# A change to a kernel

A Trainium2 kernel in raw Bass. Each change is traced through the code before it is run; then its result is given, and at the end why.

## The inputs

From the reference program:

~~~python
D_MODEL = 1024
BATCH = 1
SEQ = 256
DEPTH = 1
RET_HEADS = 4
RET_QK_DIM = 64
RET_V_DIM = 128
RET_CHUNK = 128
RET_WIDTH = RET_HEADS * RET_V_DIM
MOBA_HEADS = 8
MOBA_HEAD_DIM = 64
MOBA_WIDTH = MOBA_HEADS * MOBA_HEAD_DIM
MOBA_BLOCK = 256
MOBA_TOPK = 3
MOBA_QBLOCK = 64
REL_BUCKETS = 32
REL_MAX_DIST = 128
D_FF = -(-8 * D_MODEL // (3 * 256)) * 256
MIX_WIDTH = RET_WIDTH + MOBA_WIDTH
IN_COLS = 2 * RET_HEADS * RET_QK_DIM + 2 * RET_WIDTH + 3 * MOBA_WIDTH
EPS = 1e-6
ROPE_BASE = 10000.0
kernel_name = "hybrid_retention_moba_sandwich_block"
_drawn_inputs = setup_inputs
def setup_inputs(seed: int = 0) -> dict:
    key = jax.random.key(seed)
    ks = jax.random.split(key, 12)
    f32 = jnp.float32
    def w(k, shape, fan_in):
        return jax.random.normal(k, shape, f32) * fan_in ** -0.5
    def gain(k):
        return 1.0 + 0.02 * jax.random.normal(k, (DEPTH, D_MODEL), f32)
    return {
        "x": jax.random.normal(ks[0], (BATCH, SEQ, D_MODEL), f32),
        "w_in": w(ks[1], (DEPTH, D_MODEL, IN_COLS), D_MODEL),
        "w_out": w(ks[2], (DEPTH, MIX_WIDTH, D_MODEL), MIX_WIDTH),
        "pre_mix_norm": gain(ks[3]),
        "post_mix_norm": gain(ks[4]),
        "pre_ffn_norm": gain(ks[5]),
        "post_ffn_norm": gain(ks[6]),
        "rel_bias": 0.5 * jax.random.normal(ks[7], (REL_BUCKETS, MOBA_HEADS), f32),
        "w_gate": w(ks[8], (DEPTH, D_MODEL, D_FF), D_MODEL),
        "w_up": w(ks[9], (DEPTH, D_MODEL, D_FF), D_MODEL),
        "w_down": w(ks[10], (DEPTH, D_FF, D_MODEL), D_FF),
    }
def setup_inputs(seed=0):
    import zlib
    import numpy as np
    out = dict(_drawn_inputs(seed))
    spreads = {}
    factors = {'post_mix_norm': 3.484, 'pre_ffn_norm': 3.235, 'post_ffn_norm': 4.753}
    for name, (base, spread) in spreads.items():
        noise = np.random.default_rng([zlib.crc32(name.encode()), seed]).standard_normal(out[name].shape)
        drawn = base * np.exp(spread * noise) if base else spread * noise
        out[name] = __import__('jax').numpy.asarray(drawn.astype(out[name].dtype))
    for name, factor in factors.items():
        out[name] = (out[name] * factor).astype(out[name].dtype)
    return out
~~~

## The kernel

This version passes the check below. Parts that the changes do not touch are left out, as marked.

~~~python
import math
from contextlib import ExitStack
import numpy as np
import concourse.bass as bass
from concourse import mybir
F32 = mybir.dt.float32
F32R = mybir.dt.float32r
BF16 = mybir.dt.bfloat16
ALU = mybir.AluOpType
ACT = mybir.ActivationFunctionType
AX_X = mybir.AxisListType.X
P = 128
D = 1024
S = 256
NT = S // P
NK = D // P
RH, RD, RV = 4, 64, 128
MH, MD = 8, 64
MB = MH * MD // P
IN_COLS = 2 * RH * RD + 2 * RH * RV + 3 * MH * MD
DFF = -(-8 * D // (3 * 256)) * 256
EPS = 1e-6
BUCKETS, MAX_DIST = 32, 128
CW = 512
UNIT = 1024
RQK_COL, RV_COL, RG_COL, MQ_COL, MK_COL, MV_COL = range(6)
ORDER = [MQ_COL, MK_COL, MV_COL, RQK_COL, RV_COL, RG_COL]
NG = IN_COLS // CW
UPG = NK * CW // UNIT
KPU = UNIT // CW
N_IN = NG * UPG
# ... lines 32 to 44 stand in the diff
LO_UNITS = {16: [], 17: [21], 18: [22], 19: [23, 24]}
MASKED = 1e30
REV = 2 * P + S // 2
Q_T, K_T, S0, RQK_T = 6, 9, 10, 18
PT_LAG, PV_LAG = 2, 3
RS_SLOT = {19: [0], 20: [1, 2], 21: [3]}
# ... lines 51 to 56 stand in the diff
def hybrid_layer(nc, xt, x, g_post_mix, g_pre_ffn, g_post_ffn, rel_bias,
                 w_in, w_out, w_gu, w_dn, ident_c, rope_c, decay_c, bucket_c, bias_row, out):
    with ExitStack() as ctx:
        def sb(name, shape, dt=F32, scope=ctx):
            return scope.enter_context(nc.sbuf_tensor(name, shape, dt))
        def sem(name):
            return ctx.enter_context(nc.semaphore(name))
        raw = sb("raw", [P, RAW, UNIT])
        w_hi = sb("w_hi", [P, RING, UNIT], F32R)
        w_lo = sb("w_lo", [P, RING, UNIT], F32R)
        a_hi = sb("a_hi", [P, NK, S], F32R)
        a_lo = sb("a_lo", [P, NK, S], F32R)
        m_hi = sb("m_hi", [P, NK, S], F32R)
        m_lo = sb("m_lo", [P, NK, S], F32R)
        xs = sb("xs", [P, NT, D])
        xg = sb("xg", [P, NT, D])
        gm = sb("gm", [P, D])
        gp = sb("gp", [P, D])
# ... lines 75 to 84 stand in the diff
        RET_ = 4
        FACTORS = [(what, t) for what in (X_, RET_, MIX_, X1_, F_) for t in range(NT)]
        with ExitStack() as attn:
            v = sb("v", [P, NT, CW], scope=attn)
            rv = sb("rv", [P, NT, CW], scope=attn)
            decay = sb("decay", [P, RH, 3 * P], scope=attn)
            rope = sb("rope", [P, NT, 3, RD // 2], scope=attn)
# ... lines 92 to 103 left out
            with ExitStack() as late:
# ... lines 105 to 108 left out
                with ExitStack() as mid:
                    bias = sb("bias", [P, MH, S], scope=mid)
                    qT = sb("qT", [P, MB, S], scope=mid)
                    kT = sb("kT", [P, MB, S], scope=mid)
                    pr = sb("pr", [P, 3, 3 * P], scope=mid)
                    pT = sb("pT", [P, 2, 3 * P], scope=mid)
                with ExitStack() as tail:
                    ret = sb("ret", [P, NT, CW], scope=tail)
                    gate = sb("gate", [P, NT, CW], scope=tail)
                    mix = sb("mix", [P, NT, D], scope=tail)
# ... lines 119 to 129 stand in the diff
        bank67 = ctx.enter_context(nc.psum_tensor("bank67", [P, 2, CW], F32))
        pj = [bank01, bank23]
        wk = bank45
        po = bank67
        ro = bank01
        pm = [bank67, bank23]
# ... lines 136 to 141 stand in the diff
        warmed = sem("warmed")
        zeros_ready = sem("zeros_ready")
        hi_half = sem("hi_half")
        lo_half = sem("lo_half")
        hi_ready = sem("hi_ready")
        lo_ready = sem("lo_ready")
        w_used = sem("w_used")
        d_used = sem("d_used")
        xt_loaded = [sem(f"xt_loaded{i}") for i in range(NK // KPU)]
# ... lines 151 to 155 left out
        ident_loaded = sem("ident_loaded")
# ... lines 157 to 206 left out
        mixg_ready = sem("mixg_ready")
        mixn_ready = sem("mixn_ready")
        x1_ready = sem("x1_ready")
        gu_done = sem("gu_done")
        sil_ready = [sem(f"sil_ready{t}") for t in range(NT)]
        hid_ready = [sem(f"hid_ready{t}") for t in range(NT)]
# ... lines 213 to 230 stand in the diff
            return xT[:, NK + k * S:NK + (k + 1) * S]
        def wait_x_block(eng, k):
            if k == 0:
# ... lines 234 to 241 stand in the diff
            if t == 0:
                eng.wait_ge(proj_done, group + 1)
            else:
                eng.wait_ge(w_used, UPG * (group + 1))
        def wait_mixer(eng, t, c):
            if (t, c) == (1, 1):
# ... lines 248 to 270 stand in the diff
            for n in range(N_IN):
                if 5 <= n < 5 + NT:
                    sp.dma_start(xs[:, n - 5, :], x[(n - 5) * P:(n - 4) * P, :]).then_inc(x_loaded[n - 5], 16)
                if n == 6:
                    sp.dma_start(ident[:, :], ident_c).then_inc(ident_loaded, 16)
                if n < HALVED:
                    for i in range(KPU):
                        sp.dma_start(raw[:, n, i * CW:(i + 1) * CW], w_in[n][:, i * CW:(i + 1) * CW]
                                     ).then_inc(raw_half[n] if i == 0 else raw_loaded[n], 16)
                        if n == 0:
                            load_x(i, i + 1, xt_first if i == 0 else xt_loaded[0])
                        elif i == 0:
# ... lines 283 to 291 stand in the diff
                    sp.dma_start(decay[:, :, :], decay_c).then_inc(decay_loaded, 16)
                if n == 16:
                    sp.dma_start(gp[:, :], g_pre_ffn.broadcast_to([P, D])).then_inc(gp_loaded, 16)
                if n == 18:
                    sp.dma_start(gm[:, :], g_post_mix.broadcast_to([P, D])).then_inc(gm_loaded, 16)
# ... lines 297 to 318 stand in the diff
                    sp.dma_start(out[t * P:(t + 1) * P, c * CW:(c + 1) * CW],
                                 res[:, t, c * CW:(c + 1) * CW]).then_inc(out_stored, 16)
            sp.wait_ge(out_stored, 16 * 2 * NT)
        @block.gpsimd
        def _(pool):
            def factor(i):
                what, t = FACTORS[i]
                src = rms4[:, t, :] if what == RET_ else va[:, what, t:t + 1]
                dst = rs4[:, t, :] if what == RET_ else rstd[:, what, t:t + 1]
                pool.wait_ge(var_ready, i + 1)
                pool.tensor_tensor(dst, src, half[:, 0:src.shape[1]], ALU.pow).then_inc(rstd_ready, 1)
            pool.memset(rel[BUCKETS:BUCKETS + 1, :], 1.0).then_inc(rel_one, 1)
# ... lines 331 to 336 stand in the diff
            pool.dma_start(bias_row, brow[:, :]).then_inc(brow_stored, 16)
            for i in range(NT):
                factor(i)
            pool.wait_ge(brow_stored, 16)
            pool.wait_ge(x_lo, NK)
            pool.dma_start(bias[:, :, :], bass.AP(bias_row.tensor, 0, [[1, P], [REV, MH], [1, S]])
# ... lines 343 to 345 left out
            for t in range(NT):
                pool.wait_ge(x_loaded[t], 16)
                pool.tensor_tensor(xg[:, t, :], xs[:, t, :], gp[:, :], ALU.mult).then_inc(xg_ready, 1)
            pool.wait_ge(xg_ready, NT)
            pool.tensor_tensor(gp[:, :], gm[:, :], gp[:, :], ALU.mult).then_inc(xg_ready, 1)
# ... lines 351 to 353 left out
            for t in range(NT):
                for c in range(2):
                    cols = slice(c * CW, (c + 1) * CW)
                    pool.wait_ge(mixn_ready, 2 * t + c + 1)
                    pool.tensor_tensor(xs[:, t, cols], xs[:, t, cols], mix[:, t, cols], ALU.add
                                       ).then_inc(x1_ready, 1)
                factor(FACTORS.index((X1_, t)))
            for t in range(NT):
                factor(FACTORS.index((F_, t)))
        @block.scalar
        def _(act):
            def hi_in(n):
                wait_raw(act, n)
                if n >= RING:
# ... lines 368 to 378 stand in the diff
            for i in range(NK // KPU):
                for k in range(KPU * i, KPU * (i + 1)):
                    if i < HALVED:
                        cols = slice(k % KPU * CW, (k % KPU + 1) * CW)
                        if k % KPU == 0:
                            act.wait_ge(raw_half[i], 16)
                        else:
                            wait_raw(act, i)
                        act.activation(w_hi[:, i, cols], raw[:, i, cols], ACT.Copy
                                       ).then_inc(hi_half if k % KPU == 0 else hi_ready, 1)
                    wait_x_block(act, k)
                    act.activation(a_hi[:, k, :], x_block(k), ACT.Copy, scale=gain(k)).then_inc(x_hi, 1)
# ... lines 391 to 393 left out
            def rows_out(dst, group, scale, done):
                for t in range(NT):
                    wait_projection(act, group, t)
                    act.activation(dst[:, t, :], pj[group % 2][:, t, :], ACT.Copy,
                                   scale=scale(t)).then_inc(done, 1)
            def turned_out(dst, src, turned, done, order=lambda ap: ap):
                for t in range(NT):
                    act.wait_ge(turned, t + 1)
# ... lines 402 to 406 left out
            for u in range(N_IN):
# ... lines 408 to 419 left out
                if u == 0:
                    act.wait_ge(brow_done, 1)
                    act.activation(brow[:, :], wk[0:MH, 0, 0:REV], ACT.Copy).then_inc(brow_ready, 1)
                if u < NT:
                    act.wait_ge(w_used, 1)
# ... lines 425 to 449 left out
            for t in range(NT):
                wait_projection(act, NG - 1, t)
                act.activation(gate[:, t, :], pj[1][:, t, :], ACT.Silu, scale=r_x(t)).then_inc(gate_ready, 1)
# ... lines 453 to 469 left out
            def x1_squares(t):
                for c in range(2):
                    act.wait_ge(x1_ready, 2 * t + c + 1)
                    squares(X1_, t, c, xs[:, t, c * CW:(c + 1) * CW])
            mixer_squares(0, 0)
            mixer_squares(0, 1)
            mixer_squares(1, 0)
# ... lines 477 to 544 stand in the diff
            def small(ins):
                steps[0] += 1
                ins.then_inc(stat, 1)
                dve.wait_ge(stat, steps[0])
            def lo_in(n):
                dve.wait_ge(hi_ready, n + 1)
                dve.tensor_tensor(w_lo[:, n % RING, :], raw[:, n % RAW, :],
                                  w_hi[:, n % RING, :].bitcast(F32), ALU.subtract).then_inc(lo_ready, 1)
# ... lines 553 to 556 left out
            dve.memset(junk[:, 0:CW // 2], 0.0).then_inc(zeros_ready, 1)
            for i in range(NK // KPU):
                for k in range(KPU * i, KPU * (i + 1)):
                    if i < HALVED:
                        cols = slice(k % KPU * CW, (k % KPU + 1) * CW)
                        dve.wait_ge(hi_half if k % KPU == 0 else hi_ready, i + 1)
                        dve.tensor_tensor(w_lo[:, i, cols], raw[:, i, cols], w_hi[:, i, cols].bitcast(F32),
                                          ALU.subtract).then_inc(lo_half if k % KPU == 0 else lo_ready, 1)
                    wait_x_block(dve, k)
                    dve.wait_ge(x_hi, k + 1)
                    dve.scalar_tensor_tensor(out=a_lo[:, k, :], in0=x_block(k), scalar=gain(k),
                                             in1=a_hi[:, k, :].bitcast(F32), op0=ALU.mult,
                                             op1=ALU.subtract).then_inc(x_lo, 1)
# ... lines 570 to 572 left out
            def rotary(t):
                half = RD // 2
                r = rstd[:, X_, t:t + 1]
                src = pj[1][:, t, :].rearrange("p (n d) -> p n d", d=half)
                halves = pj[1][:, t, :].rearrange("p (n a d) -> p n a d", a=2, d=half)
                turned = rot_b[:, :].rearrange("p (n a d) -> p n a d", a=2, d=half)
# ... lines 579 to 589 left out
            def logits(h):
# ... lines 591 to 593 left out
                for t, (a, b) in enumerate([(0, P), (P, 3 * P)]):
                    ins = dve.tensor_tensor_reduce(out=pr[:, h % 3, a:b], in0=wk[:, 0, a:b],
# ... lines 596 to 599 left out
            for u in range(N_IN):
# ... lines 601 to 641 left out
                if u == MIX_T + 1:
# ... lines 643 to 655 left out
                    for t in range(NT):
                        wait_factor(dve, RET_, t)
                        dve.tensor_tensor(ret[:, t, :].rearrange("p (h e) -> p h e", e=RV),
                                          ro[:, t, :].rearrange("p (h e) -> p h e", e=RV),
                                          rs4[:, t, :].unsqueeze(2).broadcast_to([P, RH, RV]),
                                          ALU.mult).then_inc(ret_ready, 1)
# ... lines 662 to 676 left out
            def scaled(t):
                if t == 0:
                    dve.wait_ge(xg_ready, NT + 1)
                for c in range(2):
                    cols = slice(c * CW, (c + 1) * CW)
# ... lines 682 to 693 left out
                for c in range(2):
                    cols = slice(c * CW, (c + 1) * CW)
                    dve.scalar_tensor_tensor(out=xg[:, t, cols], in0=mix[:, t, cols],
                                             scalar=rstd[:, MIX_, t:t + 1], in1=xg[:, t, cols],
                                             op0=ALU.mult, op1=ALU.add).then_inc(hg_ready, 1)
# ... lines 699 to 704 left out
            def residual(t):
                for c in range(2):
                    cols = slice(c * CW, (c + 1) * CW)
                    dve.scalar_tensor_tensor(out=mix[:, t, cols], in0=pm[t][:, c, :],
                                             scalar=rstd[:, MIX_, t:t + 1], in1=gm[:, cols],
                                             op0=ALU.mult, op1=ALU.mult).then_inc(mixn_ready, 1)
# ... lines 711 to 772 stand in the diff
                    cols = slice(c * CW, (c + 1) * CW)
                    if c == 0:
# ... lines 775 to 782 stand in the diff
                    cols = slice(c * CW, (c + 1) * CW)
                    dve.scalar_tensor_tensor(out=res[:, t, cols], in0=res[:, t, cols],
                                             scalar=rstd[:, F_, t:t + 1], in1=xs[:, t, cols],
                                             op0=ALU.mult, op1=ALU.add).then_inc(res_ready, 1)
        @block.tensor
        def _(pe):
            def product(acc, hi, lo, wh, wl, first, last):
                pe.matmul(acc, hi, wh, start=first, stop=False)
                pe.matmul(acc, hi, wl, start=False, stop=False)
                return pe.matmul(acc, lo, wh, start=False, stop=last)
            def tile(t):
                return slice(t * P, (t + 1) * P)
            def turn(dst, src, blocks, done):
                for b in range(blocks):
                    ins = pe.transpose(dst[:, b * P:(b + 1) * P], src[:, b * P:(b + 1) * P], ident[:, :])
                ins.then_inc(done, 1)
# ... lines 799 to 802 left out
            def first_unit(u):
                for i in range(KPU):
                    k, cols = KPU * u + i, slice(i * CW, (i + 1) * CW)
                    pe.wait_ge(hi_half if i == 0 else hi_ready, u + 1)
# ... lines 807 to 810 left out
                    pe.wait_ge(lo_half if i == 0 else lo_ready, u + 1)
# ... lines 812 to 815 left out
                    for t in range(NT):
                        ins = pe.matmul(pj[0][:, t, :], a_lo[:, k, tile(t)], w_hi[:, u, cols],
                                        start=False, stop=(k == NK - 1))
                        if t == 0 and k == NK - 1:
                            ins.then_inc(proj_done, 1)
                ins.then_inc(w_used, 1)
            def head_rows(h):
                return slice(64 * (h % 2), 64 * (h % 2) + 64)
            for u in range(N_IN):
# ... lines 825 to 827 left out
                else:
                    pe.wait_ge(lo_ready, u + 1)
                for t in range(0 if u < HALVED else NT):
# ... lines 831 to 839 left out
                    for i in range(KPU):
# ... lines 841 to 843 left out
                        ins = product(pj[g % 2][:, t, :], a_hi[:, k, tile(t)], a_lo[:, k, tile(t)],
                                      w_hi[:, u % RING, i * CW:(i + 1) * CW],
                                      w_lo[:, u % RING, i * CW:(i + 1) * CW],
                                      first=(k == 0), last=(k == NK - 1))
# ... lines 848 to 867 left out
                if 0 <= u - S0 < MH:
                    h = u - S0
                    rows, b = head_rows(h), h // 2
# ... lines 871 to 884 left out
                if 0 <= u - (S0 + PV_LAG) < MH:
                    h = u - (S0 + PV_LAG)
                    cols = slice(h * MD, (h + 1) * MD)
# ... lines 888 to 898 left out
                for h in RS_SLOT.get(u, []):
                    rows, b = head_rows(h), h // 2
# ... lines 901 to 909 left out
                    pe.matmul(wk[:, RS_BANK[h], 2 * P:3 * P], rT[rows, 2 + b, tile(1)],
                              rT[rows, b, tile(1)], start=True, stop=True).then_inc(rs_done, 1)
                for h in RPV_SLOT.get(u, []):
                    cols = slice(h * RV, (h + 1) * RV)
# ... lines 914 to 925 left out
            def mixer(t, part, c, between=None):
                for i in range(4 * part, 4 * part + 4):
                    k, n = WOUT_K[i], N_IN + i
                    if t == 0:
                        pe.wait_ge(lo_ready, n + 1)
                    ins = product(pm[t][:, c, :], m_hi[:, k, tile(t)], m_lo[:, k, tile(t)],
                                  w_hi[:, n % RING, c * CW:(c + 1) * CW],
                                  w_lo[:, n % RING, c * CW:(c + 1) * CW],
                                  first=(i == 0), last=(i == N_OUT - 1))
                    if t == 1 and c == 1:
                        ins.then_inc(w_used, 1)
# ... lines 937 to 952 left out
            def turn_scaled(t, c):
                pe.wait_ge(hg_ready, 2 * t + c + 1)
                if t == 1:
                    pe.wait_ge(alo_ready, c + 1)
                turn(ph[:, c, :], xg[:, t, c * CW:(c + 1) * CW], 4, hg_turned)
# ... lines 958 to 977 stand in the diff
                    elif s == GU - 1:
# ... lines 979 to 1029 stand in the diff
                   / np.float32(math.log(MAX_DIST / exact)) * np.float32(BUCKETS - exact)).astype(np.int32)
    return np.where(n < exact, n, np.minimum(far, BUCKETS - 1))
def _constants():
    ident = np.eye(P, dtype=np.float32)
    half = RD // 2
    inv = np.float32(10000.0) ** (-np.arange(half, dtype=np.float32) / np.float32(half))
# ... lines 1036 to 1045 left out
    past = n >= 0
    bucket[_bucket(np.maximum(n, 0))[past], np.arange(REV)[past]] = -1.0
    bucket[BUCKETS, ~past] = MASKED
    return {"ident_c": ident, "rope_c": rope, "decay_c": decay, "bucket_c": bucket}
def _laid_out(i):
    def a(name):
# ... lines 1052 to 1059 stand in the diff
        "x": x,
        "g_post_mix": a("post_mix_norm"),
        "g_pre_ffn": a("pre_ffn_norm"),
        "g_post_ffn": a("post_ffn_norm"),
# ... lines 1064 to 1071 stand in the diff
    from concourse.bass_utils import run_bass_kernel_spmd
    arrays = {k: np.ascontiguousarray(v) for k, v in {**_laid_out(inputs), **_constants()}.items()}
    nc = bacc.Bacc("TRN2", target_bir_lowering=False, num_devices=1)
    args = {k: nc.dram_tensor(f"in_{k}", v.shape, mybir.dt.from_np(v.dtype), kind="ExternalInput").ap()
            for k, v in arrays.items()}
    args["bias_row"] = nc.dram_tensor("bias_row", (MH, REV), F32, kind="Internal").ap()
# ... lines 1078 to 1081 left out
~~~

## The check

Each version is built for the chip and then run in the instruction-level simulator with its race detector on. The run must end, and the outputs must be finite and agree with the reference within bounds. A version can fail by a data race, a semaphore race, a deadlock, NaN or inf, wrong values, a read of memory that it has not written, or a refusal by the build. The simulator fills memory that was never written with NaN and refuses most reads of bytes that still belong to an earlier tile. The race detector takes semaphore waits and drains, with what follows from them, as order. Queue order serves between TensorE's matmuls and transposes, except in the row-tile case below; on another engine it does not order a compute instruction's write after an earlier compute instruction's read, whatever the distance. It also counts as data races, when nothing orders them, two engines on one PSUM bank and 32-partition quadrant, reads included; two matmuls from different row tiles of one tiling mode into one bank and quadrant; and two Pool instructions in which different Q7 cores both read or both write the same 16 partitions, the cores being counted from each operand's start partition. A wait on an engine's compute instruction covers its earlier compute instructions. Most reads of SBUF or PSUM bytes last written under another tensor's name are refused, padding included.

## Change 1, to the kernel above

~~~diff
--- before.py
+++ after.py
@@ -32,13 +32,13 @@
 WOUT_K = [4, 5, 6, 7, 0, 1, 2, 3]
 N_OUT = len(WOUT_K)
 FG = 256
-NF = DFF // FG
 GU = NK * 2 * FG // UNIT
-DN = FG * D // (P * UNIT)
-PER = GU + DN
+FIRST = FG // P
+NB = DFF // P
 RAW = 6
 RING = 8
 DRING = 4
+HBUF = 4
 HALVED = 4
 WARM = 10
 LEAD = 5
@@ -51,6 +51,13 @@
 RS_BANK = [0, 0, 1, 0]
 RPV_SLOT = {21: [0, 1], 22: [2, 3]}
 MIX_T = 22
+BASE = N_IN + N_OUT + GU
+FFN = [("gu", 2 * b + i) for b in (FIRST,) for i in range(2)] + [("dn", b) for b in range(FIRST)]
+for _b in range(FIRST + 1, NB):
+    FFN += [("gu", 2 * _b), ("gu", 2 * _b + 1), ("dn", _b - 1)]
+FFN += [("dn", NB - 1)]
+N_ALL = BASE + len(FFN)
+LEAD_FFN = 6
 def backwards(ap):
     *outer, (step, n) = [list(d) for d in ap.ap]
     return bass.AP(ap.tensor, ap.offset + (n - 1) * step, [*outer, [-step, n]])
@@ -75,10 +82,14 @@
         gf = sb("gf", [P, D])
         junk = sb("junk", [P, CW])
         ident = sb("ident", [P, P])
+        ones = sb("ones", [P, P])
+        diag = sb("diag", [P, NT, P])
+        r_row = sb("r_row", [P, S])
         ms = sb("ms", [P, 4, NT, 2])
         va = sb("va", [P, 4, NT])
         rstd = sb("rstd", [P, 4, NT])
         nq = sb("nq", [P, NT])
+        rf = sb("rf", [P, NT])
         half = sb("half", [P, RH])
         warm = sb("warm", [P, RH])
         X_, MIX_, X1_, F_ = range(4)
@@ -119,11 +130,12 @@
         with ExitStack() as ffn:
             d_hi = sb("d_hi", [P, DRING, UNIT], F32R, scope=ffn)
             d_lo = sb("d_lo", [P, DRING, UNIT], F32R, scope=ffn)
-            h_hi = sb("h_hi", [P, NT, DN, P], F32R, scope=ffn)
-            h_lo = sb("h_lo", [P, NT, DN, P], F32R, scope=ffn)
-            sil = sb("sil", [P, NT, FG], scope=ffn)
-            hid = sb("hid", [P, NT, FG], scope=ffn)
+            h_hi = sb("h_hi", [P, HBUF, S], F32R, scope=ffn)
+            h_lo = sb("h_lo", [P, HBUF, S], F32R, scope=ffn)
             res = sb("res", [P, NT, D], scope=ffn)
+            zed = sb("zed", [P, 2, S], scope=ffn)
+            sil = sb("sil", [P, 2, S], scope=ffn)
+            hid = sb("hid", [P, 2, S], scope=ffn)
         bank01 = ctx.enter_context(nc.psum_tensor("bank01", [P, 2, CW], F32))
         bank23 = ctx.enter_context(nc.psum_tensor("bank23", [P, 2, CW], F32))
         bank45 = ctx.enter_context(nc.psum_tensor("bank45", [P, 2, CW], F32))
@@ -136,6 +148,8 @@
         ph = bank45
         pg = bank01
         pt = bank45
+        pb = [bank01, bank45]
+        pr_row = bank67
         pf = [bank67, bank23]
         raw_half = [sem(f"raw_half{i}") for i in range(HALVED)]
         raw_loaded = [sem(f"raw_loaded{i}") for i in range(RAW)]
@@ -213,18 +227,24 @@
         h_turned = [sem(f"h_turned{t}") for t in range(NT)]
         hhi_ready = [sem(f"hhi_ready{t}") for t in range(NT)]
         hlo_ready = [sem(f"hlo_ready{t}") for t in range(NT)]
-        dn_done = sem("dn_done")
+        ones_ready = sem("ones_ready")
+        diag_ready = sem("diag_ready")
+        row_done = sem("row_done")
+        row_ready = sem("row_ready")
+        rf_ready = sem("rf_ready")
+        z_ready = sem("z_ready")
+        s_ready = sem("s_ready")
+        hb_ready = sem("hb_ready")
+        hbhi_ready = sem("hbhi_ready")
+        hblo_ready = sem("hblo_ready")
         f_done = sem("f_done")
         res_part = sem("res_part")
         res_ready = sem("res_ready")
         out_stored = sem("out_stored")
-        def gu_n(g, s):
-            return N_IN + N_OUT + GU + PER * (g - 1) + s
-        def dn_n(g, j):
-            if isinstance(g, int) and g == NF - 1:
-                return N_IN + N_OUT + GU + PER * g + j
-            return N_IN + N_OUT + GU + PER * g + GU + j
-        assert PER == RAW
+        def unit_n(kind, i):
+            return BASE + FFN.index((kind, i))
+        def w_place(kind, i):
+            return N_IN + N_OUT + (GU if kind == "gu" else 0) + i - (2 * FIRST if kind == "gu" else 0)
         def gain(k):
             return xT[:, k:k + 1]
         def x_block(k):
@@ -234,8 +254,8 @@
                 eng.wait_ge(xt_first, 16)
             elif k == 1 or k % KPU == 0:
                 eng.wait_ge(xt_loaded[k // KPU], 16)
-        def wait_raw(eng, n, rounds=0):
-            eng.wait_ge(raw_loaded[n % RAW], 16 * rounds + 16 * (n // RAW + 1))
+        def wait_raw(eng, n):
+            eng.wait_ge(raw_loaded[n % RAW], 16 * (n // RAW + 1))
         def wait_factor(eng, what, t):
             eng.wait_ge(rstd_ready, FACTORS.index((what, t)) + 1)
         def wait_projection(eng, group, t):
@@ -248,23 +268,18 @@
                 eng.wait_ge(w_used, N_IN + N_OUT)
             else:
                 eng.wait_ge(wm_done, 2 * t + c + 1)
-        def wait_gate_up(eng, g, t):
+        def wait_gate_up(eng, t):
             if t == 0:
-                eng.wait_ge(gu_done, g + 1)
+                eng.wait_ge(gu_done, 1)
             else:
-                eng.wait_ge(w_used, GU * g + (N_IN + N_OUT + GU))
-        def wait_down(eng, g, t):
-            if t == 0:
-                eng.wait_ge(dn_done, g + 1)
-            else:
-                eng.wait_ge(d_used, DN * g + DN)
+                eng.wait_ge(w_used, BASE)
         block = ctx.enter_context(nc.Block())
         @block.sync
         def _(sp):
-            def load(n, slot, src):
-                if not (isinstance(n, int) and n < RAW):
+            def load(n, src):
+                if n >= RAW:
                     sp.wait_ge(lo_ready, n - RAW + 1)
-                sp.dma_start(raw[:, slot, :], src).then_inc(raw_loaded[slot], 16)
+                sp.dma_start(raw[:, n % RAW, :], src).then_inc(raw_loaded[n % RAW], 16)
             def load_x(k0, k1, done):
                 a, b = (NK + k0 * S if k0 else 0), NK + k1 * S
                 sp.dma_start(xT[:, a:b], xt[:, a:b]).then_inc(done, 16)
@@ -283,9 +298,9 @@
                             load_x(KPU * n, KPU * (n + 1), xt_loaded[n])
                 elif n < NK // KPU:
                     load_x(KPU * n, KPU * (n + 1), xt_loaded[n])
-                    load(n, n % RAW, w_in[n])
+                    load(n, w_in[n])
                 else:
-                    load(n, n % RAW, w_in[n])
+                    load(n, w_in[n])
                 if n == 12:
                     sp.dma_start(rope[:, :, :, :], rope_c).then_inc(rope_loaded, 16)
                 if n == 15:
@@ -297,22 +312,11 @@
                 if n == 20:
                     sp.dma_start(gf[:, :], g_post_ffn.broadcast_to([P, D])).then_inc(gf_loaded, 16)
             for i in range(N_OUT):
-                load(N_IN + i, (N_IN + i) % RAW, w_out[i])
-            base = N_IN + N_OUT
-            for s in range(GU):
-                load(base + s, (base + s) % RAW, w_gu[s])
-            def group(g, n0):
-                for s in range(GU):
-                    load(gu_n(g, s), (n0 + s) % RAW, w_gu[GU * g + s])
-                for j in range(DN):
-                    load(dn_n(g - 1, j), (n0 + GU + j) % RAW, w_dn[DN * (g - 1) + j])
-            group(1, gu_n(1, 0))
-            group(2, gu_n(2, 0))
-            with sp.Fori(3, NF - 1, 2) as g:
-                group(g, gu_n(3, 0))
-                group(g + 1, gu_n(4, 0))
-            for j in range(DN):
-                load(dn_n(NF - 1, j), dn_n(NF - 1, j) % RAW, w_dn[DN * (NF - 1) + j])
+                load(N_IN + i, w_out[i])
+            for i in range(GU):
+                load(N_IN + N_OUT + i, w_gu[i])
+            for i, (kind, of) in enumerate(FFN):
+                load(BASE + i, w_gu[GU - 2 * FIRST + of] if kind == "gu" else w_dn[of])
             for t in range(NT):
                 for c in range(2):
                     sp.wait_ge(res_ready, 2 * t + c + 1)
@@ -331,6 +335,7 @@
             pool.wait_ge(rel_one, 1)
             pool.memset(half[:, :], -0.5).then_inc(half_ready, 1)
             pool.wait_ge(half_ready, 1)
+            pool.memset(ones[:, :], 1.0).then_inc(ones_ready, 1)
             pool.dma_start(rel[0:BUCKETS, :], rel_bias).then_inc(rel_loaded, 16)
             pool.dma_start(bucket[:, :], bucket_c).then_inc(rel_loaded, 16)
             pool.wait_ge(brow_ready, 1)
@@ -368,11 +373,11 @@
                     act.wait_ge(w_used, n - RING + 1)
                 act.activation(w_hi[:, n % RING, :], raw[:, n % RAW, :], ACT.Copy).then_inc(hi_ready, 1)
             squared = [0]
-            def squares(what, t, c, src):
+            def squares(what, t, c, src, scale=1.0 / math.sqrt(D)):
                 if squared[0]:
                     act.wait_ge(sq_done, squared[0])
                 squared[0] += 1
-                act.activation(junk[:, 0:CW], src, ACT.Square, scale=1.0 / math.sqrt(D),
+                act.activation(junk[:, 0:CW], src, ACT.Square, scale=scale,
                                accum_out=ms[:, what, t, c:c + 1]).then_inc(sq_done, 1)
             act.wait_ge(half_ready, 1)
             act.activation(warm[:, :], half[:, :], ACT.Copy).then_inc(warmed, 1)
@@ -477,68 +482,75 @@
             a_hi_part(0, 0)
             mixer_squares(1, 1)
             a_hi_part(0, 1)
-            def hi_gu(g, s, g0):
-                n0 = gu_n(g0, s)
-                wait_raw(act, n0, g - g0)
-                a0 = N_IN + N_OUT + GU * g0 + s
-                act.wait_ge(w_used, N_IN + N_OUT + GU * g + s - RING + 1)
-                act.activation(w_hi[:, a0 % RING, :], raw[:, n0 % RAW, :], ACT.Copy).then_inc(hi_ready, 1)
-            def hi_dn(g, j, g0):
-                n0 = dn_n(g0, j)
-                wait_raw(act, n0, g - g0)
-                if not (isinstance(g, int) and DN * g + j < DRING):
-                    act.wait_ge(d_used, DN * g + j - DRING + 1)
-                act.activation(d_hi[:, (DN * g0 + j) % DRING, :], raw[:, n0 % RAW, :], ACT.Copy
-                               ).then_inc(hi_ready, 1)
-            def silu(g, t):
-                wait_gate_up(act, g, t)
-                if not (isinstance(g, int) and g == 0):
-                    act.wait_ge(hid_ready[t], g)
+            def hi_ffn(i):
+                kind, of = FFN[i]
+                n = BASE + i
+                wait_raw(act, n)
+                if kind == "gu":
+                    place = w_place(kind, of)
+                    act.wait_ge(w_used, place - RING + 1)
+                    act.activation(w_hi[:, place % RING, :], raw[:, n % RAW, :], ACT.Copy).then_inc(hi_ready, 1)
+                else:
+                    if of >= DRING:
+                        act.wait_ge(d_used, of - DRING + 1)
+                    act.activation(d_hi[:, of % DRING, :], raw[:, n % RAW, :], ACT.Copy).then_inc(hi_ready, 1)
+            def silu_rows(t):
+                wait_gate_up(act, t)
                 act.activation(sil[:, t, :], pg[:, t, 0:FG], ACT.Silu, scale=rstd[:, X1_, t:t + 1]
                                ).then_inc(sil_ready[t], 1)
-            def h_hi_part(g, t):
-                act.wait_ge(h_turned[t], g + 1)
-                if not (isinstance(g, int) and g == 0):
-                    wait_down(act, g - 1, t)
-                act.activation(h_hi[:, t, :, :], pt[:, t, 0:FG].rearrange("p (b i) -> p b i", i=P),
+            def h_hi_rows(t):
+                act.wait_ge(h_turned[t], 1)
+                act.activation(h_hi[:, 0:FIRST, t * P:(t + 1) * P],
+                               pt[:, t, 0:FG].rearrange("p (b i) -> p b i", i=P),
                                ACT.Copy).then_inc(hhi_ready[t], 1)
-            def group(g, g0, more=True):
-                if more:
-                    for s in range(GU - 1):
-                        hi_gu(g + 1, s, g0 + 1)
-                silu(g, 0)
-                h_hi_part(g - 1, 1)
-                if more:
-                    hi_gu(g + 1, GU - 1, g0 + 1)
-                for j in range(DN):
-                    hi_dn(g, j, g0)
-                silu(g, 1)
-                h_hi_part(g, 0)
-            hi_gu(1, 0, 1)
+            def diagonal(t):
+                wait_factor(act, X1_, t)
+                if t == 0:
+                    act.wait_ge(ident_loaded, 16)
+                act.activation(diag[:, t, :], ident[:, :], ACT.Copy, scale=rstd[:, X1_, t:t + 1]
+                               ).then_inc(diag_ready, 1)
+            def silu_block(b):
+                i = b - FIRST
+                act.wait_ge(z_ready, i + 1)
+                if i < 2:
+                    act.wait_ge(hid_ready[i], 1)
+                else:
+                    act.wait_ge(hb_ready, i - 1)
+                act.activation(sil[:, b % 2, :], zed[:, b % 2, :], ACT.Silu).then_inc(s_ready, 1)
+            def h_hi_block(b):
+                act.wait_ge(hb_ready, b - FIRST + 1)
+                if b >= HBUF:
+                    act.wait_ge(d_used, b - HBUF + 1)
+                act.activation(h_hi[:, b % HBUF, :], hid[:, b % 2, :], ACT.Copy).then_inc(hbhi_ready, 1)
+            hi_ffn(0)
             a_hi_part(1, 0)
-            hi_gu(1, 1, 1)
+            hi_ffn(1)
             a_hi_part(1, 1)
             x1_squares(0)
-            hi_gu(1, 2, 1)
-            wait_factor(act, X1_, 0)
-            silu(0, 0)
-            hi_gu(1, 3, 1)
+            hi_ffn(2)
+            diagonal(0)
+            silu_rows(0)
+            hi_ffn(3)
             x1_squares(1)
-            hi_dn(0, 0, 0)
-            wait_factor(act, X1_, 1)
-            silu(0, 1)
-            h_hi_part(0, 0)
-            hi_dn(0, 1, 0)
-            group(1, 1)
-            with act.Fori(2, NF - 2, 2) as g:
-                group(g, 2)
-                group(g + 1, 3)
-            group(NF - 1, NF - 1, more=False)
-            h_hi_part(NF - 1, 1)
+            hi_ffn(4)
+            diagonal(1)
+            silu_rows(1)
+            h_hi_rows(0)
+            hi_ffn(5)
+            h_hi_rows(1)
+            for b in range(FIRST, NB):
+                nxt = LEAD_FFN + 3 * (b - FIRST)
+                silu_block(b)
+                for i in range(nxt, min(nxt + 2, len(FFN))):
+                    hi_ffn(i)
+                h_hi_block(b)
+                for i in range(nxt + 2, min(nxt + 3, len(FFN))):
+                    hi_ffn(i)
+            act.wait_ge(rf_ready, 1)
             for t in range(NT):
                 for c in range(2):
                     act.wait_ge(f_done, 2 * t + c + 1)
-                    squares(F_, t, c, pf[t][:, c, :])
+                    squares(F_, t, c, pf[t][:, c, :], scale=rf[:, t:t + 1])
         @block.vector
         def _(dve):
             steps = [0]
@@ -711,62 +723,77 @@
             dve.wait_ge(gm_loaded, 16)
             scaled(0)
             scaled(1)
-            def lo_gu(g, s, g0):
-                n0 = gu_n(g0, s)
-                slot = (N_IN + N_OUT + GU * g0 + s) % RING
-                dve.wait_ge(hi_ready, gu_n(g, s) + 1)
-                dve.tensor_tensor(w_lo[:, slot, :], raw[:, n0 % RAW, :], w_hi[:, slot, :].bitcast(F32),
+            def lo_ffn(i):
+                kind, of = FFN[i]
+                n = BASE + i
+                dve.wait_ge(hi_ready, n + 1)
+                slot = w_place(kind, of) % RING if kind == "gu" else of % DRING
+                hi, lo = (w_hi, w_lo) if kind == "gu" else (d_hi, d_lo)
+                dve.tensor_tensor(lo[:, slot, :], raw[:, n % RAW, :], hi[:, slot, :].bitcast(F32),
                                   ALU.subtract).then_inc(lo_ready, 1)
-            def lo_dn(g, j, g0):
-                n0 = dn_n(g0, j)
-                slot = (DN * g0 + j) % DRING
-                dve.wait_ge(hi_ready, dn_n(g, j) + 1)
-                dve.tensor_tensor(d_lo[:, slot, :], raw[:, n0 % RAW, :], d_hi[:, slot, :].bitcast(F32),
-                                  ALU.subtract).then_inc(lo_ready, 1)
-            def hidden(g, t):
-                dve.wait_ge(sil_ready[t], g + 1)
-                if not (isinstance(g, int) and g == 0):
-                    dve.wait_ge(h_turned[t], g)
-                dve.scalar_tensor_tensor(out=hid[:, t, :], in0=pg[:, t, FG:2 * FG],
-                                         scalar=rstd[:, X1_, t:t + 1], in1=sil[:, t, :],
-                                         op0=ALU.mult, op1=ALU.mult).then_inc(hid_ready[t], 1)
-            def h_lo_part(g, t):
-                dve.wait_ge(hhi_ready[t], g + 1)
-                dve.tensor_tensor(h_lo[:, t, :, :], pt[:, t, 0:FG].rearrange("p (b i) -> p b i", i=P),
-                                  h_hi[:, t, :, :].bitcast(F32), ALU.subtract).then_inc(hlo_ready[t], 1)
-            def group(g, g0, more=True):
-                if more:
-                    for s in range(GU - 1):
-                        lo_gu(g + 1, s, g0 + 1)
-                hidden(g, 0)
-                h_lo_part(g - 1, 1)
-                if more:
-                    lo_gu(g + 1, GU - 1, g0 + 1)
-                for j in range(DN):
-                    lo_dn(g, j, g0)
-                hidden(g, 1)
-                h_lo_part(g, 0)
+            def hidden_rows(t):
+                dve.wait_ge(sil_ready[t], 1)
+                dve.tensor_tensor(hid[:, t, :], pg[:, t, FG:2 * FG], sil[:, t, :], ALU.mult
+                                  ).then_inc(hid_ready[t], 1)
+            def h_lo_rows(t):
+                dve.wait_ge(hhi_ready[t], 1)
+                dve.tensor_tensor(h_lo[:, 0:FIRST, t * P:(t + 1) * P],
+                                  pt[:, t, 0:FG].rearrange("p (b i) -> p b i", i=P),
+                                  h_hi[:, 0:FIRST, t * P:(t + 1) * P].bitcast(F32), ALU.subtract
+                                  ).then_inc(hlo_ready[t], 1)
+            def z_block(b):
+                i = b - FIRST
+                dve.wait_ge(w_used, w_place("gu", 2 * b) + 1)
+                if i >= 2:
+                    dve.wait_ge(s_ready, i - 1)
+                dve.tensor_tensor(zed[:, b % 2, :], pb[b % 2][:, 0, 0:S], r_row[:, :], ALU.mult
+                                  ).then_inc(z_ready, 1)
+            def hidden_block(b):
+                i = b - FIRST
+                dve.wait_ge(w_used, w_place("gu", 2 * b + 1) + 1)
+                dve.wait_ge(s_ready, i + 1)
+                if i < 2:
+                    dve.wait_ge(h_turned[i], 1)
+                else:
+                    dve.wait_ge(hblo_ready, i - 1)
+                dve.tensor_tensor(hid[:, b % 2, :], pb[b % 2][:, 1, 0:S], sil[:, b % 2, :], ALU.mult
+                                  ).then_inc(hb_ready, 1)
+            def h_lo_block(b):
+                dve.wait_ge(hbhi_ready, b - FIRST + 1)
+                dve.tensor_tensor(h_lo[:, b % HBUF, :], hid[:, b % 2, :], h_hi[:, b % HBUF, :].bitcast(F32),
+                                  ALU.subtract).then_inc(hblo_ready, 1)
             residual(0)
             a_lo_part(1, 0)
-            lo_gu(1, 0, 1)
+            lo_ffn(0)
             a_lo_part(1, 1)
             residual(1)
             factor(X1_, 0, 10)
-            lo_gu(1, 1, 1)
-            hidden(0, 0)
-            lo_gu(1, 2, 1)
-            lo_gu(1, 3, 1)
+            lo_ffn(1)
+            lo_ffn(2)
+            hidden_rows(0)
+            lo_ffn(3)
             factor(X1_, 1, 12)
-            lo_dn(0, 0, 0)
-            hidden(0, 1)
-            h_lo_part(0, 0)
-            lo_dn(0, 1, 0)
-            group(1, 1)
-            with dve.Fori(2, NF - 2, 2) as g:
-                group(g, 2)
-                group(g + 1, 3)
-            group(NF - 1, NF - 1, more=False)
-            h_lo_part(NF - 1, 1)
+            lo_ffn(4)
+            hidden_rows(1)
+            h_lo_rows(0)
+            wait_factor(dve, X1_, NT - 1)
+            dve.tensor_scalar(rf[:, :], rstd[:, X1_, :], 1.0 / math.sqrt(D), None, ALU.mult).then_inc(rf_ready, 1)
+            lo_ffn(5)
+            h_lo_rows(1)
+            dve.wait_ge(row_done, 1)
+            dve.tensor_copy(r_row[:, :], pr_row[:, 0, 0:S]).then_inc(row_ready, 1)
+            dve.wait_ge(row_ready, 1)
+            for b in range(FIRST, NB):
+                nxt = LEAD_FFN + 3 * (b - FIRST)
+                z_block(b)
+                for i in range(nxt, min(nxt + 1, len(FFN))):
+                    lo_ffn(i)
+                hidden_block(b)
+                for i in range(nxt + 1, min(nxt + 2, len(FFN))):
+                    lo_ffn(i)
+                h_lo_block(b)
+                for i in range(nxt + 2, min(nxt + 3, len(FFN))):
+                    lo_ffn(i)
             dve.wait_ge(gf_loaded, 16)
             for t in range(NT):
                 for c in range(2):
@@ -775,8 +802,9 @@
                         dve.wait_ge(sq_done, 13 + 2 * t)
                     else:
                         factor(F_, t, 14 + 2 * t)
-                    dve.tensor_tensor(res[:, t, cols], pf[t][:, c, :], gf[:, cols], ALU.mult
-                                      ).then_inc(res_part, 1)
+                    dve.scalar_tensor_tensor(out=res[:, t, cols], in0=pf[t][:, c, :],
+                                             scalar=rstd[:, X1_, t:t + 1], in1=gf[:, cols],
+                                             op0=ALU.mult, op1=ALU.mult).then_inc(res_part, 1)
                 wait_factor(dve, F_, t)
                 dve.wait_ge(res_part, 2 * t + 2)
                 for c in range(2):
@@ -958,20 +986,18 @@
             mixer(1, 1, 0).then_inc(wm_done, 1)
             mixer(1, 1, 1, between=lambda: turn_scaled(0, 0))
             turn_scaled(0, 1)
-            def gate_up(g, t, g0, hook=None):
-                if not (isinstance(g, int) and g == 0):
-                    pe.wait_ge(hid_ready[t], g)
+            def gate_up_rows(t, hook=None):
                 for s in range(GU):
-                    a0 = N_IN + N_OUT + GU * g0 + s
+                    n = N_IN + N_OUT + s
                     if t == 0:
-                        pe.wait_ge(lo_ready, (gu_n(g, s) if g0 else N_IN + N_OUT + s) + 1)
+                        pe.wait_ge(lo_ready, n + 1)
                     for i in range(KPU):
                         k = KPU * s + i
-                        if g0 == 0 and k % 4 == 0:
+                        if k % 4 == 0:
                             pe.wait_ge(alo_ready, 2 * t + k // 4 + 1)
                         ins = product(pg[:, t, :], a_hi[:, k, tile(t)], a_lo[:, k, tile(t)],
-                                      w_hi[:, a0 % RING, i * CW:(i + 1) * CW],
-                                      w_lo[:, a0 % RING, i * CW:(i + 1) * CW],
+                                      w_hi[:, n % RING, i * CW:(i + 1) * CW],
+                                      w_lo[:, n % RING, i * CW:(i + 1) * CW],
                                       first=(k == 0), last=(k == NK - 1))
                     if t == 1:
                         ins.then_inc(w_used, 1)
@@ -979,51 +1005,74 @@
                         ins.then_inc(gu_done, 1)
                     if hook:
                         hook(s)
-            def turn_hidden(g, t):
-                pe.wait_ge(hid_ready[t], g + 1)
-                if not (isinstance(g, int) and g == 0):
-                    pe.wait_ge(hlo_ready[t], g)
-                turn(pt[:, t, :], hid[:, t, :], DN, h_turned[t])
-            def down(g, t, g0, last=False):
-                pe.wait_ge(hlo_ready[t], g + 1)
-                if g0 == 0:
+            def turn_rows(t):
+                pe.wait_ge(hid_ready[t], 1)
+                turn(pt[:, t, :], hid[:, t, :], FIRST, h_turned[t])
+            def factor_row():
+                pe.wait_ge(ones_ready, 1)
+                pe.wait_ge(diag_ready, NT)
+                pe.wait_ge(x1_ready, 2)
+                pe.matmul(pr_row[:, 0, 0:S], ones[:, :], diag[:, :, :].rearrange("p t i -> p (t i)"),
+                          start=True, stop=True).then_inc(row_done, 1)
+            def turned_block(b, up):
+                i = b - FIRST
+                n, slot = unit_n("gu", 2 * b + up), w_place("gu", 2 * b + up) % RING
+                if i == 0:
+                    pe.wait_ge(hid_ready[up], 1)
+                elif i == 1:
+                    pe.wait_ge(hlo_ready[up], 1)
+                elif up:
+                    pe.wait_ge(hb_ready, i - 1)
+                else:
+                    pe.wait_ge(z_ready, i - 1)
+                pe.wait_ge(lo_ready, n + 1)
+                acc = pb[b % 2][:, up, 0:S]
+                for k in range(NK):
+                    wh, wl = w_hi[:, slot, k * P:(k + 1) * P], w_lo[:, slot, k * P:(k + 1) * P]
+                    pe.matmul(acc, wh, a_hi[:, k, :], start=(k == 0), stop=False)
+                    pe.matmul(acc, wh, a_lo[:, k, :], start=False, stop=False)
+                    ins = pe.matmul(acc, wl, a_hi[:, k, :], start=False, stop=(k == NK - 1))
+                ins.then_inc(w_used, 1)
+            def down(b, t, c):
+                n = unit_n("dn", b)
+                if b < FIRST:
+                    pe.wait_ge(hlo_ready[t], 1)
+                else:
+                    pe.wait_ge(hblo_ready, b - FIRST + 1)
+                if b == 0:
                     pe.wait_ge(x1_ready, 2 * t + 2)
-                for c in range(2):
-                    for j in range(DN):
-                        slot = (DN * g0 + j) % DRING
-                        if t == 0 and c == 0:
-                            pe.wait_ge(lo_ready, dn_n(g, j) + 1)
-                        ins = product(pf[t][:, c, :], h_hi[:, t, j, :], h_lo[:, t, j, :],
-                                      d_hi[:, slot, c * CW:(c + 1) * CW],
-                                      d_lo[:, slot, c * CW:(c + 1) * CW],
-                                      first=(g0 == 0 and j == 0), last=(last and j == DN - 1))
-                        if t == 1 and c == 1 and not last:
-                            ins.then_inc(d_used, 1)
-                    if last:
-                        ins.then_inc(f_done, 1)
-                if t == 0 and not last:
-                    ins.then_inc(dn_done, 1)
-            def group(g, g0):
-                gate_up(g, 0, g0)
-                turn_hidden(g - 1, 1)
-                down(g - 1, 0, g0 - 1)
-                gate_up(g, 1, g0)
-                turn_hidden(g, 0)
-                down(g - 1, 1, g0 - 1)
+                    pe.wait_ge(row_ready, 1)
+                pe.wait_ge(lo_ready, n + 1)
+                ins = product(pf[t][:, c, :], h_hi[:, b % HBUF, tile(t)], h_lo[:, b % HBUF, tile(t)],
+                              d_hi[:, b % DRING, c * CW:(c + 1) * CW], d_lo[:, b % DRING, c * CW:(c + 1) * CW],
+                              first=(b == 0), last=(b == NB - 1))
+                return ins
+            def down_block(b):
+                for t in range(NT):
+                    for c in range(2):
+                        ins = down(b, t, c)
+                ins.then_inc(d_used, 1)
             def scaled_hook(s):
                 if s >= 2:
                     turn_scaled(1, s - 2)
-            gate_up(0, 0, 0, hook=scaled_hook)
-            gate_up(0, 1, 0)
-            turn_hidden(0, 0)
-            group(1, 1)
-            with pe.Fori(2, NF - 2, 2) as g:
-                group(g, 2)
-                group(g + 1, 3)
-            group(NF - 1, NF - 1)
-            turn_hidden(NF - 1, 1)
-            down(NF - 1, 0, NF - 1, last=True)
-            down(NF - 1, 1, NF - 1, last=True)
+            gate_up_rows(0, hook=scaled_hook)
+            gate_up_rows(1)
+            turn_rows(0)
+            turned_block(FIRST, 0)
+            turn_rows(1)
+            factor_row()
+            turned_block(FIRST, 1)
+            for b in range(FIRST):
+                down_block(b)
+            for b in range(FIRST + 1, NB):
+                turned_block(b, 0)
+                turned_block(b, 1)
+                if b < NB - 1:
+                    down_block(b - 1)
+            for t in range(NT):
+                for c in range(2):
+                    down(NB - 2, t, c)
+                    down(NB - 1, t, c).then_inc(f_done, 1)
 def _bucket(n):
     exact = BUCKETS // 2
     far = exact + (np.log(np.maximum(n, 1).astype(np.float32) / np.float32(exact))
@@ -1052,8 +1101,9 @@
         return np.asarray(i[name])
     x = a("x")[0]
     w_in = a("w_in")[0].reshape(UPG, KPU, P, NG, CW)[:, :, :, ORDER]
-    gate = a("w_gate")[0].reshape(GU, KPU, P, NF, FG)
-    up = a("w_up")[0].reshape(GU, KPU, P, NF, FG)
+    gate, up = a("w_gate")[0], a("w_up")[0]
+    rows = np.stack([gate[:, :FG], up[:, :FG]], 1).reshape(GU, KPU, P, 2 * FG).transpose(0, 2, 1, 3)
+    turned = np.stack([gate, up], 1).reshape(NK, P, 2, NB, P)[:, :, :, FIRST:].transpose(3, 2, 1, 0, 4)
     return {
         "xt": np.concatenate([a("pre_mix_norm")[0].reshape(NK, P).T,
                               x.T.reshape(NK, P, S).transpose(1, 0, 2).reshape(P, NK * S)], 1),
@@ -1064,8 +1114,8 @@
         "rel_bias": a("rel_bias"),
         "w_in": w_in.transpose(3, 0, 2, 1, 4).reshape(N_IN, P, UNIT),
         "w_out": a("w_out")[0].reshape(NK, P, D)[WOUT_K],
-        "w_gu": np.stack([gate, up], 4).transpose(3, 0, 2, 1, 4, 5).reshape(NF * GU, P, UNIT),
-        "w_dn": a("w_down")[0].reshape(NF * DN, P, D),
+        "w_gu": np.concatenate([rows.reshape(GU, P, UNIT), turned.reshape(2 * (NB - FIRST), P, UNIT)]),
+        "w_dn": a("w_down")[0].reshape(NB, P, D),
     }
 def kernel(**inputs):
     import concourse.bacc as bacc
~~~

### Trace

1. The hunks, in order.
 - Constants: NF, DN and PER go. FIRST=2, NB=22, HBUF=4, BASE=24+8+4=36, and the 62-entry FFN list arrive.
 - SBUF: ones, diag, r_row and rf are new. In scope `ffn`, h_hi and h_lo become [P,4,S], and sil, hid and the new zed follow res.
 - PSUM names: pb=[bank01, bank45], pr_row=bank67.
 - Semaphores: dn_done goes; ten arrive (row, z, s, hb, hbhi, hblo and others).
 - Helpers: unit_n, w_place, simpler waits.
 - Sync: flat loads replace the Fori.
 - Pool: memset of ones.
 - Scalar: hi_ffn, silu_rows, diagonal, silu_block, h_hi_block, `squares` with a scale.
 - Vector: lo_ffn, z_block, hidden_block, h_lo_block, and r applied in res.
 - TensorE: gate_up_rows, turn_rows, factor_row, turned_block, down.
 - Host layout: w_gu and w_dn.

2. Index arithmetic. FFN runs gu4, gu5, dn0, dn1, gu6, gu7, dn2, gu8, gu9, dn3 … gu42 at 58, gu43 at 59, dn20 at 60, dn21 at 61. w_place("gu", i) = 36+i-4 = 32+i, so gu4 is place 36, matching w_used=36 after the rows part. The load `w_gu[GU - 2*FIRST + of]` is w_gu[of]. The host has four row units, then unit 2(b-2)+up at offset 4, which is 2b+up. The transpose (3,2,1,0,4) gives [b, up, p, k, j], and turned_block reads k*P to (k+1)*P: consistent.

3. Does the mathematics survive dropping r from hidden_rows? `hid` is up·silu(r·gate) without the outer r on both paths. The factor returns in `res = pf*rstd[X1]*gf`, and the squares use rf = rstd/√D, giving the mean square of r·f. The turned path needs r along the free axis: ones.T @ diag sums one nonzero per column, so r_row[:, 128t+i] is token r. Values agree.

4. bank01 and bank45 under turned_block. b=2: bank01 bank 0 waits hid_ready[0]≥1, which follows sil_ready[0], so both readers of pg are finished; bank 1 waits hid_ready[1]. b=3: bank45 waits hlo_ready[up], after the h_hi read. b=4 (i=2): `z_ready ≥ 1` and `hb_ready ≥ 1` cover block 2's two readers. b=21 (i=19): z_ready≥18 is block 19, the last user of bank45. The Trainium skill's PSUM page asks for guarding per bank × quadrant; up=0 and up=1 lie in separate banks.

5. Could pr_row collide in bank67? factor_row waits x1_ready≥2; the Pool add follows mixn_ready, hence residual(0), which needs the MIX factor and its squares. down(0,0,0) then waits `row_ready` before `first=True` on that bank. bank23 is covered by x1_ready≥4. Each pf accumulator fills one whole bank, so interleaved groups keep their own zero regions. Closed.

6. SBUF rotation. zed: z_block i≥2 waits s_ready≥i-1. sil: the first two blocks wait hid_ready[i], later ones hb_ready≥i-1. hid: h_turned[i], then hblo_ready≥i-1, which follows the ScalarE read through hbhi_ready. h_hi slot 0 at b=4 needs d_used≥1; slot 1 at b=21 needs d_used≥18. down_block supplies counts to 20 (blocks 0..19), enough for dn21's d_used≥18. r_row is written and waited on before z_block reads it; h_lo_block's read of hid stands behind hbhi_ready.

7. Is there a cycle between queues? First trip: hi_ffn(0) waits w_used≥29 and hi_ffn(5) waits 32, all from the mixer. lo_ffn(2) precedes hidden_rows(0), and its hi_ffn(2) precedes silu_rows(0). diagonal(1) needs the factor from dve after lo_ffn(3), which needs only hi_ffn(3). TensorE reaches down0 needing row_ready; dve gives it after h_lo_rows(1). Trip b=2: ScalarE does silu, hi 6, 7, h_hi, hi 8; dve does z, lo 6, hidden, lo 7, h_lo, lo 8. Each lo waits an earlier hi, and h_hi_block needs hidden_block, which precedes lo 7.
 Middle b=10: hi 30 is dn10, d_used≥7; hi 31 is gu24, place 56, w_used≥49, long met. Last: b=19 takes 57..59, b=20 takes 60 and 61, b=21 none. TensorE skips down_block(20) and ends with down 20 then 21 per bank, f_done on the latter. hblo_ready≥20 equals the 20 blocks. No cycle.

8. Do earlier ffn writes hit live attention bytes? d_hi slots 0 and 1 (offset 0–8192) are now written before x1_squares(1), over v and rv exactly; TensorE has passed those reads, as w_used≥30 shows. sil and hid sit at 51200–55296. mix's own offset depends on left-out lines. The printed mid tensors take 24064 bytes above the tail's base, and mix ends 16384 above it; if attention fits at all, step 9 bounds that base at about 32080, so mix ends near 48464, below sil. The bytes of d_lo at 16384–24576 lie under left-out tensors; no printed line shows one alive there.

9. Space. Top-level: 24576 + 65536 + 32768 + 16384 + 8192 + 4096 + 2048 + 512 + (512+1024+1024) + 176 = 156848. ffn: 32768 + 8192 + 8192 + 6144 = 55296. Sum 212144 plus small padding, against about 208 KiB from the Trainium skill's SBUF page. That fits by under 1 KiB. The attention side grows by about 2.6 KB and its total cannot be formed.

10. Tail. Squares of (0,0) end at sq_done 13, and dve's read waits 13, then 14, 15, 16; the bank is never shared. rf is waited by rf_ready, and rstd[X1] by wait_factor. Operands: the [P,1] scale pointer, one PSUM input per VectorE instruction, and Pool away from PSUM are all legal.

11. No fault follows from the printed lines. The riskiest new access is pr_row in bank67 before down, closed by `pe.wait_ge(row_ready, 1)`. What remains open is unseen attention space and offsets: a build refusal, or a race over overlaid bytes. The forecast is a pass.

Verdict before the run: it passes the check (chance of passing: 80 in 100).

### Result

The version passed the check. It also gave the right result on a Trainium2 chip.

## Why change 1 passed

A near version failed with a data race:

~~~text
RaceCondition: Single-core race (core 0)
WRITE(hid) without proper synchronization with prior op READ(mix) which is Pool instruction #25, but this WRITE is only synchronized with Pool instructions through #24.
Prior Instruction I-309 :  PL TensorTensor wait:S[mixn_ready]>=3 out=[dt.float32@xs_set+1024:[[2048, 128], [1, 512]]] in=[dt.float32@xs_set+1024:[[2048, 128], [1, 512]], dt.float32@mix_set+1024:[[2048, 128], [1, 512]]] op=AluOpType.add  update:S[x1_ready]++1
[cut]
~~~

From that version to this one:

~~~diff
--- before.py
+++ after.py
@@ -133,8 +133,8 @@
             h_hi = sb("h_hi", [P, HBUF, S], F32R, scope=ffn)
             h_lo = sb("h_lo", [P, HBUF, S], F32R, scope=ffn)
+            res = sb("res", [P, NT, D], scope=ffn)
             zed = sb("zed", [P, 2, S], scope=ffn)
             sil = sb("sil", [P, 2, S], scope=ffn)
             hid = sb("hid", [P, 2, S], scope=ffn)
-            res = sb("res", [P, NT, D], scope=ffn)
         bank01 = ctx.enter_context(nc.psum_tensor("bank01", [P, 2, CW], F32))
         bank23 = ctx.enter_context(nc.psum_tensor("bank23", [P, 2, CW], F32))
~~~

The place that could most easily have broken is where the `ffn` tensors overlay `mix`, which Pool still reads for `x1`.

`hidden_rows(0)` follows `sil_ready[0]`, hence `diagonal(0)` and the X1 factor of tile 0. Pool issues its adds for t=1 only after that factor. So the first write of `hid` has no order against the t=1 reads of `mix`, and only the addresses can keep them apart.

In the near version `zed`, `sil` and `hid` follow `h_lo`, so `hid` starts at byte 45056 of the `ffn` scope. The message names a write of `hid` against Pool #25, the add with `mixn_ready]>=3` (t=1, c=0), ordered only through #24. That write is likely `hidden_rows(0)`; the message does not print it.

Here `res = sb("res", [P, NT, D], scope=ffn)` stands ahead of those three and takes 40960–49152, which moves `hid` to 53248. By the printed sizes and the roughly 208 KiB of step 9, `mix` ends at about 48464 at most, below `zed` at 49152. `res` lies over `mix` instead, but is written only after the down products, behind `pe.wait_ge(x1_ready, 2 * t + 2)` and the factors.

The rule comes from the check: a wait on an engine's compute instruction covers that one and its earlier compute instructions, with what follows from the wait, but not the later ones on that engine. The message applies it.

The trace in hindsight. The forecast was right. Step 8 decided it: it placed `sil` and `hid` at 51200–55296 and bounded the end of `mix` at 48464 (24064 bytes of `mid`, a base of at most 32080, plus 16384), which is the separation the near version lacked. Step 11 named `pr_row` as the riskiest access, where the near run shows the overlay to be the tight place. Steps 8 and 9 leaned on left-out lines for the bytes under `d_lo` and for the attention total; the pass settles both for the build and the race detector.

To carry over. When tensors of a later scope are resized or reordered over an earlier scope's bytes, compute each one's offset and check that its first write waits for the last reader of whatever lies beneath, on every engine.
